# A change to a kernel

A Trainium2 kernel in raw Bass. Each change is traced through the code before it is run; then its result is given, and at the end why.

## The inputs

From the reference program:

~~~python
D_MODEL = 1024
BATCH = 1
SEQ = 256
DEPTH = 1
CHUNK = 64
MIX_WIDTH = D_MODEL
POOL_WIDTH = D_MODEL // 2
POOL_GROUPS = 4
POOL_GROUP_DIM = POOL_WIDTH // POOL_GROUPS
POOL_WINDOWS = (2, 4, 8, 16)
GDN_WIDTH = MIX_WIDTH - POOL_WIDTH
GDN_HEADS = 4
GDN_HEAD_DIM = GDN_WIDTH // GDN_HEADS
CONV_WIDTH = 4
D_FF = 4 * D_MODEL
EPS = 1e-6
IN_WIDTH = POOL_WIDTH + 4 * GDN_WIDTH + 2 * GDN_HEADS
DEPTH_2 = 2
N_MIXERS = 2
N_LAYERS_A = (DEPTH_2 + 1) // 2
N_LAYERS_B = DEPTH_2 // 2
SGU_BLOCK = 128
SGU_WIDTH = 2 * D_MODEL
SGU_GROUPS = 16
SGU_GROUP_DIM = SGU_WIDTH // SGU_GROUPS
RWKV_HEAD_DIM = 64
RWKV_HEADS = D_MODEL // RWKV_HEAD_DIM
DECAY_LORA = 64
AAA_LORA = 64
MV_LORA = 32
GATE_LORA = 128
FFN_HIDDEN = 4 * D_MODEL
RMS_EPS = 1e-6
LN_EPS = 1e-5
GN_EPS = 64e-5
_drawn_inputs = setup_inputs
def setup_inputs(seed=0):
    out = dict(first_inputs(seed))
    for name, value in second_inputs(seed + 1).items():
        if name != "x":
            out[name + "_2"] = value
    return out
def setup_inputs(seed=0):
    import zlib
    import numpy as np
    out = dict(_drawn_inputs(seed))
    spreads = {}
    factors = {'norm_mix': 2.822,
     'gdn_norm': 6.502,
     'norm_mlp': 3.088,
     'sgu_b_in_2': 4.931,
     'sgu_ln_g_2': 3.876,
     'sgu_ln_b_2': 8.0,
     'rwkv_w_lora_a_2': 8.0,
     'rwkv_w_lora_b_2': 8.0,
     'rwkv_a0_2': 5.141,
     'rwkv_ln_g_2': 5.074,
     'rwkv_ln_b_2': 8.0}
    for name, (base, spread) in spreads.items():
        noise = np.random.default_rng([zlib.crc32(name.encode()), seed]).standard_normal(out[name].shape)
        drawn = base * np.exp(spread * noise) if base else spread * noise
        out[name] = __import__('jax').numpy.asarray(drawn.astype(out[name].dtype))
    for name, factor in factors.items():
        out[name] = (out[name] * factor).astype(out[name].dtype)
    return out
~~~

## The kernel

This version passes the check below. Parts that the changes do not touch are left out, as marked.

~~~python
from contextlib import ExitStack
import concourse.bass as bass
import numpy as np
from concourse import mybir
F32 = mybir.dt.float32
F32R = mybir.dt.float32r
ALU = mybir.AluOpType
ACT = mybir.ActivationFunctionType
AX_X = mybir.AxisListType.X
P = 128
T = 256
D = 1024
KT = D // P
# ... lines 14 to 40 left out
for _name, _n in [
    ("norm_mix", 8), ("conv_w", 48), ("pool_scale", 4), ("gdn_norm", 1), ("norm_mlp", 8),
# ... lines 43 to 50 left out
CMATS = {}
# ... lines 52 to 77 left out
    def add(self, instruction):
        instruction.then_inc(self.semaphore, 1)
        self.n += 1
        return self.n
    def settle(self, n=None):
        self.engine.wait_ge(self.semaphore, self.n if n is None else n)
# ... lines 84 to 86 left out
def build_on(ctx, nc, dram, out, last_phase):
# ... lines 88 to 95 left out
    raw = [sb(f"raw{s}", [P, UNIT]) for s in range(RING)]
    whi = [sb(f"w_high{s}", [P, UNIT], F32R) for s in range(RING)]
    wlo = [sb(f"w_low{s}", [P, UNIT], F32R) for s in range(RING)]
    low_at = nc.sbuf_base - RING * UNIT * 4
    over_low = [nc.alloc_sbuf_tensor_at(f"sb_over_low{s}", [P, UNIT], F32, offset=low_at + 4 * UNIT * s)
                for s in range(RING)]
    x = sb("x", [P, KT, T])
    vec = sb("vectors", [P, NV])
    cm = sb("constants", [P, NCM])
    shared = sb("shared", [P, 3 * UNIT])
    at = nc.sbuf_base - 3 * UNIT * 4
    def place(name, offset, shape, dtype=F32):
        return nc.alloc_sbuf_tensor_at("sb_" + name, shape, dtype, offset=at + 4 * offset)
    act_parts = place("act_parts", 0, [P, 2, KT, T], F32R)
    act_hi, act_lo = act_parts[:, 0], act_parts[:, 1]
    hid_hi = place("hidden_high", 2 * UNIT, [P, 4, T], F32R)
    hid_lo = place("hidden_low", 2 * UNIT + 4 * T, [P, 4, T], F32R)
    over_act = place("over_act", 0, [P, 2 * UNIT])
    over_hid = place("over_hidden", 2 * UNIT, [P, UNIT])
    ARENA = 16896
    arena = sb("arena", [P, ARENA])
    arena_at = nc.sbuf_base - 4 * ARENA
    def in_arena(name, start, shape, dtype):
        return nc.alloc_sbuf_tensor_at("sb_" + name, shape, dtype, offset=arena_at + 4 * start)
    banks = ctx.enter_context(nc.psum_tensor("banks", [P, 4096], F32))
    bank = [banks[:, 512 * b:512 * b + 512] for b in range(8)]
    def carve(start, *shape):
        n = int(np.prod(shape))
        assert start + n <= ARENA, (start, n, ARENA)
        v = arena[:, start:start + n]
        if len(shape) == 2:
            v = v.rearrange("p (a b) -> p a b", b=shape[1])
        elif len(shape) == 3:
            v = v.rearrange("p (a b c) -> p a b c", b=shape[1], c=shape[2])
        return v
    def vcol(name, k=0, n=1):
        a = VECS[name][0]
        return vec[:, a + k:a + k + n]
    def cmat(name, k=0):
        a, n = CMATS[name]
        return cm[:, a + k * P:a + k * P + min(P, n)]
    def tap_weight(t, tap):
        wt = {0: 4, 1: 0, 2: 8}[t // 4] + t % 4
        return vcol("conv_w", 4 * wt + 3 - tap)
    ident, ones = cmat("ident"), sb("ones", [P, P])[:, :]
    f32 = lambda ap: ap.bitcast(F32)
    two = lambda ap: ap.rearrange("p (a b) -> p a b", a=2)
    def over(ap, n):
        return ap.rearrange("p (a b) -> p a b", a=1).broadcast_to([P, n, ap.shape[1]])
    half_of = lambda w, t: w[:, t * KT * P:t * KT * P + KT * P]
    landed = [sem(f"unit_landed{s}") for s in range(RING)]
    hi_done = sem("unit_high")
    lo_done = sem("unit_low")
    w_used = sem("unit_used")
    EXACT = range(U_WO - 1, U_WO)
    split_count = lambda u: u + 1 - sum(e <= u for e in EXACT)
    def landed_value(u):
        n = u // RING + 1
        return 16 * n
    act_chain, dve_chain, pool_chain = sem("act_chain"), sem("dve_chain"), sem("pool_chain")
    vec_in, cm_in, ab_in, wpool_in = (sem(n) for n in (
        "vectors_in", "constants_in", "ab_weights_in", "pool_weights_in"))
    x_in = [sem(f"x_in{h}") for h in range(2)]
    half_landed = [sem(f"half_landed{j}") for j in range(2)]
    hi_half, lo_half = sem("half_high"), sem("half_low")
    log_g = sem("log_decays_by_token")
    const_set, edges_set, blocks_set = sem("constants_set"), sem("edges_set"), sem("blocks_set")
    mx_diag, mx_base, mx_wide = sem("mixer_diagonals"), sem("mixer_base_inverted"), sem("mixer_wt_spread")
# ... lines 164 to 169 stand in the diff
    ss_done = sem("square_sums")
    r_done = sem("scales")
    x_done, x_tile = sem("residual"), sem("residual_last_but_one")
    X_MIX, X_FFN1, X_FIN, X_SGU, X_FFN2, X_RWKV, X_FFN3 = 0, 4, 8, 12, 16, 20, 24
    OUT_TILES = [(0, 1), (1, 2), (2, 4), (4, 6), (6, 8)]
    proj_out = sem("proj_taken")
    ab_ps, ab_col, rtok_ps = sem("ab_in_psum"), sem("gates_by_token"), sem("token_scales_in_psum")
    g_ready, gsum_ps, decay_done = sem("log_decays"), sem("decay_sums_in_psum"), sem("decays")
    decay_mask, at_done = sem("masked_decays"), sem("attention")
    conv_first, conv_done, silu_done = sem("first_tap"), sem("convolved"), sem("activated")
    box_sum = sem("trailing_sums")
    kqn_done, prod_ps = sem("keys_queries_normalised"), sem("products_in_psum")
    tr_ps, tr_done = sem("transposed_in_psum"), sem("transposed")
    pool_sum, pool_ps = sem("pooled"), sem("pool_mixed_in_psum")
    step_ps, step_sb = sem("step_in_psum"), sem("step_taken")
    z_done = sem("gate_z")
    lt_ready = sem("l_transposed")
    inv_lt, inv_x_ps, inv_x, inv_d_ps = (sem(n) for n in (
        "inv_level", "inv_x_psum", "inv_x", "inv_d_psum"))
    inv_wt, inv_t_ps, inv_w = sem("inv_wt"), sem("inv_t_psum"), sem("inv_w")
    h_hi, h_lo = sem("hidden_hi"), sem("hidden_lo")
    half_copied, unit_taken, x_added = sem("half_copied"), sem("ffn_unit_taken"), sem("ffn_part_added")
    last_tile = sem("ffn_last_tile_in_psum")
    acc_ps = sem("accumulated")
    out_used = sem("output_activation_used")
    sq_folded, sq_paired, sq_gathered = sem("squares_folded"), sem("squares_paired"), sem("squares_gathered")
    wo_done = sem("mixer_outputs_used")
    stored = sem("stored")
    MX = Buffers()
    MX.pre, MX.pre_v = carve(0, 8, T + 3), carve(14424, 4, T + 3)
    MX.WT, MX.mix = carve(0, 8, P), carve(1040, 4, T)
    MX.pu = carve(2072, 4, T + 16)
    MX.qkv = carve(3160, 12, T)
    MX.z, MX.box = carve(6232, 4, T), carve(6232, 4, T)
    MX.ET, MX.R = carve(7256, 8, P), carve(7256, 8, P)
    MX.AT = carve(8280, 8, P)
    MX.LT, MX.GS = carve(9304, 8, P), carve(9304, 8, P)
    MX.sq = carve(10328, KT, T)
    MX.rko = carve(11352, 4, T)
    MX.Vt = carve(12376, 8, P)
    by_32 = lambda o: carve(o, 8, 32)
    MX.L4, MX.X4, MX.X5 = by_32(10328), by_32(10584), by_32(10840)
    MX.W6, MX.X6 = carve(12376, 8, 64), carve(12888, 8, 64)
    MX.vn, MX.GO = carve(13400, 8, P), carve(13400, 4, P)
    MX.doubling = [carve(1040 + (T + 16) * i, T + 16) for i in range(2)]
    MX.Kd, MX.S = carve(14424, 4, P), carve(14936, 4, P)
    MX.qg = sb("keys_by_token", [P, 4, P])
    MX.rB = carve(15460, T)
    MX.wpool = carve(15716, 4, P)
    MX.wab = carve(16228, KT, 8)
    MX.s = [carve(16308 + 8 * i, CH, 4) for i in range(12)]
    MX.ab_t = carve(16404, T)[0:8, :]
    MX.B, MX.Wb = over_hid[:, 0:1024], arena[:, 12376:13400]
    MX.D = over_hid[:, 1024:2048]
    in_blocks = lambda v: v.rearrange("p (a b) -> p a b", b=32)
    MX.Wc, MX.E = in_blocks(over_hid[:, 0:1024]), in_blocks(over_hid[:, 1024:2048])
    halves_of = lambda v: v.rearrange("p (s r) -> p s r", s=2)[:, :, 0:512].rearrange("p s (a b) -> p s a b", b=32)
    MX.B16, MX.W16 = halves_of(over_hid[:, 0:1056]), halves_of(arena[:, 12376:13432])
    epst = sb("epsilons", [P, 6])
    wab_hi, wab_lo = sb("ab_high", [P, KT, 8], F32R), sb("ab_low", [P, KT, 8], F32R)
    ffn_v = [(dram["w_up"], dram["w_down"]),
             (dram["ffn_w1_0"], dram["ffn_w2_0"]),
             (dram["ffn_w1_1"], dram["ffn_w2_1"])]
    FFN_U = [U_FFN1, U_FFN2, U_FFN3]
    IN_COLS = [4, 5, 2, 3, 0, 1, 6, 7, 8, 9]
    CONV_UNITS = [0, 1, 2, 3, 6, 7]
    OUT_BANKS = [4, 5, 2, 3]
    FB = Buffers()
    FB.r, FB.h = carve(0, 2, T), carve(512, 2, T)
# ... lines 239 to 278 left out
    FFN_A = [A_FFN1, A_FFN2, A_FFN3]
# ... lines 280 to 380 left out
    def _(sp):
        def load(u, s, srcs, i=None, i_step=0):
            if i is None:
                if u - RING in EXACT:
                    sp.wait_ge(w_used, u - RING + 1)
                elif u >= RING:
# ... lines 387 to 423 left out
        for h in range(2):
            sp.dma_start(x[:, 4 * h:4 * h + 4, :], dram["x_t"][:, 4 * h:4 * h + 4, :]).then_inc(x_in[h], 16)
# ... lines 426 to 449 left out
        if on["rwkv"]:
            for q in range(3):
                for c in range(4):
# ... lines 453 to 459 left out
                    elif (q, c) == (1, 1):
# ... lines 461 to 473 left out
    def _(pool):
        chain = Chain(pool, pool_chain)
# ... lines 476 to 494 left out
                    dst = MX.doubling[d % 2]
                    chain.add(pool.tensor_tensor(dst[:, lo:], src[:, lo:], src[:, lo - w:T + 16 - w], ALU.add))
                    src = dst
                else:
                    pool.tensor_tensor(MX.box[:, g, :], src[:, 16:], src[:, 16 - w:T + 16 - w], ALU.add)\
                        .then_inc(box_sum, 1)
                    pool.wait_ge(box_sum, g + 1)
        def fold_squares(j):
            pool.wait_ge(sq_done, SQ[("ffn1", "ffn2", "ffn3")[j]] + 1)
            for n in (4, 2):
                chain.add(pool.tensor_tensor(FB.sq[:, 0:n, :], FB.sq[:, 0:n, :], FB.sq[:, n:2 * n, :], ALU.add))
                chain.settle()
            pool.tensor_tensor(FB.ss[j], FB.sq[:, 0, :], FB.sq[:, 1, :], ALU.add).then_inc(sq_folded, 1)
        if on["ffn1"]:
            fold_squares(0)
        if on["sgu"]:
            pool.wait_ge(sgu_in, 48)
            pool.memset(SG.ws[64:P, :, 0:64], 0.0).then_inc(mask_done, 1)
        if on["ffn2"]:
            fold_squares(1)
        if on["rwkv"]:
            pool.wait_ge(sq_done, SQ["rwkv"] + 2)
            chain.add(pool.tensor_tensor(RW.sq[:, 0:2, :], RW.sq[:, 0:2, :], RW.sq[:, 2:4, :], ALU.add))
            chain.settle()
            pool.tensor_tensor(RW.sq[:, 0, :], RW.sq[:, 0, :], RW.sq[:, 1, :], ALU.add).then_inc(sq_paired, 1)
            for k in range(KT):
                p = 8 * MIXES[5] + k
                pool.wait_ge(a_hi, A_RWKV + 16 + k + 1)
                pool.wait_ge(a_lo, A_RWKV + 16 + k + 1)
                pool.tensor_scalar(RW.XS[:, k, :], RW.H[:, k, 1:T + 1], RW.omm[:, p:p + 1], None, ALU.mult)\
                    .then_inc(xs_part, 1)
            pool.wait_ge(scaled, 8)
            chain.add(pool.memset(arena[:, 7176:8200], 0.0))
            chain.settle()
            pool.memset(arena[:, 7176:8200:NB + 1], 1.0).then_inc(base_set, 1)
            for k in range(KT):
                pool.wait_ge(xs_done, 16 + k + 1)
                pool.wait_ge(a_hi, A_RWKV + 24 + k + 1)
                pool.tensor_tensor(act_lo[:, k, :], RW.XS[:, k, :], f32(act_hi[:, k, :]), ALU.subtract)\
                    .then_inc(a_lo, 1)
            pool.wait_ge(w_used, U_WO)
            pool.memset(RW.W6[0:32, :, 32:64], 0.0).then_inc(w_corner, 1)
        if on["end"]:
            fold_squares(2)
            pool.wait_ge(sq_done, SQ["final"] + 2)
            pool.tensor_tensor(FB.sq[:, 0:2, :], FB.sq[:, 0:2, :], FB.sq[:, 2:4, :], ALU.add).then_inc(sq_paired, 1)
    @block.scalar
    def _(act):
        chain = Chain(act, act_chain)
        def high(u, i=None):
            s = u % RING
            if type(i) is int:
                u, i = u + 4 * i, None
            if i is None:
                act.wait_ge(landed[s], landed_value(u))
                if u >= RING:
                    act.wait_ge(w_used, u - RING + 1)
            else:
                act.wait_ge(landed[s], i * 16 + landed_value(u))
                act.wait_ge(w_used, i * 4 + (u - RING + 1))
            nc.scalar.activation(whi[s][:], raw[s][:], ACT.Copy).then_inc(hi_done, 1)
        def rsqrt_of_sums(dst, ps, n, eps=EPS):
            chain.add(nc.scalar.activation(dst, ps, ACT.Ln, scale=1.0 / n, bias=eps_col(eps)))
            chain.settle()
            return nc.scalar.activation(dst, dst, ACT.Exp, scale=-0.5)
        def eps_col(e):
            return {EPS: epst[:, 0:1], GN_EPS: epst[:, 1:2], LN_EPS: epst[:, 2:3]}[e]
        act.dma_start(vec[:], dram["vectors"]).then_inc(vec_in, 16)
# ... lines 563 to 571 stand in the diff
        def x_squares(h):
            hs = slice(4 * h, 4 * h + 4)
# ... lines 574 to 581 stand in the diff
        act.wait_ge(ab_in, 16)
        nc.scalar.activation(wab_hi[:], MX.wab[:], ACT.Copy).then_inc(ab_col, 1)
        act.wait_ge(ss_done, 1)
        act.wait_ge(const_set, 1)
        rsqrt_of_sums(MX.rB, bank[7][:, 0:T], D).then_inc(r_done, 1)
        s = MX.s
        def first_tap(i):
            act.wait_ge(proj_out, CONV_UNITS[i] + 1)
            for t in (2 * i, 2 * i + 1):
                pre = MX.pre[:, t, :] if t < 8 else MX.pre_v[:, t - 8, :]
                nc.scalar.activation(MX.qkv[:, t, :], pre[:, 3:T + 3], ACT.Copy, scale=tap_weight(t, 0))\
                    .then_inc(conv_first, 1)
        def silu(i):
            act.wait_ge(conv_done, 2 * i + 2)
            kq = MX.qkv[:, 2 * i:2 * i + 2, :]
            nc.scalar.activation(kq, kq, ACT.Silu).then_inc(silu_done, 1)
            if i < 4:
                act.wait_ge(silu_done, i + 1)
                nc.scalar.activation(MX.sq[:, 2 * i:2 * i + 2, :], kq, ACT.Square).then_inc(sq_done, 1)
        def scale_of(i):
            act.wait_ge(ss_done, 2 + i)
            rsqrt_of_sums(MX.sq[:, 2 * i:2 * i + 2, :], two(bank[4 + i % 2][:]), 1.0).then_inc(r_done, 1)
        eight = lambda ap: ap.rearrange("p (a b) -> p a b", a=8)
        def take_x(n, dst, src):
            act.wait_ge(inv_x_ps, n)
            nc.scalar.activation(dst, eight(src), ACT.Copy).then_inc(inv_x, 1)
        high(2)
        first_tap(0)
        high(3)
        silu(0)
        first_tap(1)
        high(4)
        silu(1)
        log_exp()
        act.wait_ge(ab_col, 4)
        chain.add(nc.scalar.activation(s[2], s[0], ACT.Abs))
        chain.add(nc.scalar.activation(s[5], s[1], ACT.Exp, scale=-1.0))
        chain.add(nc.scalar.activation(s[4][:, 0, :], vcol("a_log", 0, 4), ACT.Exp))
        chain.settle()
        chain.add(nc.scalar.activation(s[2], s[2], ACT.Exp, scale=-1.0))
        chain.settle()
        nc.scalar.activation(s[3], s[2], ACT.Ln, bias=1.0).then_inc(ab_col, 1)
        scale_of(0)
        scale_of(1)
        high(5)
        first_tap(2)
        for m in range(CH):
            act.wait_ge(gsum_ps, m + 1)
            nc.scalar.activation(MX.ET[:, 4 * m:4 * m + 4, :], bank[4 + m][:].rearrange("p (a b) -> p a b", a=4),
                                 ACT.Exp).then_inc(decay_done, 1)
        high(6)
        act.wait_ge(gsum_ps, 3)
        nc.scalar.activation(MX.qg[:], bank[7][:].rearrange("p (a b) -> p a b", a=4), ACT.Exp).then_inc(decay_done, 1)
        nc.scalar.activation(s[8].rearrange("p a b -> p (a b)"), bank[6][:, 20:28], ACT.Exp).then_inc(decay_done, 1)
        act.wait_ge(blocks_set, 2)
        act.wait_ge(lt_ready, 2)
        for b in range(4):
            rows = slice(32 * b, 32 * b + 32)
            last = nc.scalar.activation(in_blocks(MX.D)[rows, :, 0:8].rearrange("p i n -> p n i"),
                                        MX.LT[rows, :, 32 * b:32 * b + 32], ACT.Copy)
        last.then_inc(mx_diag, 1)
        act.wait_ge(blocks_set, 3)
        for b in range(0, P, 32):
            last = nc.scalar.activation(MX.L4[b:b + 16, :, 16:32], MX.LT[b:b + 16, :, b + 16:b + 32], ACT.Copy)
        last.then_inc(mx_l4, 1)
        first_tap(3)
        high(7)
# ... lines 649 to 653 left out
        for b in (0, 32):
            last = nc.scalar.activation(MX.W6[b:b + 32, :, b:b + 32],
                                        MX.Wc[b:b + 32, :, 0:8].rearrange("p c n -> p n c"), ACT.Copy)
# ... lines 657 to 661 left out
        for b in range(4):
            last = nc.scalar.activation(MX.WT[:, :, 32 * b:32 * b + 32],
                                        MX.E[:, :, 0:8].rearrange("p i n -> p n i"), ACT.Copy,
                                        scale=cm[:, CMATS["quads"][0] + b:CMATS["quads"][0] + b + 1])
        last.then_inc(mx_wide, 1)
        act.wait_ge(inv_d_ps, 2)
        nc.scalar.activation(MX.W6[32:64, :, 0:32], eight(bank[5][32:64, T:2 * T]), ACT.Copy).then_inc(inv_w, 1)
# ... lines 669 to 677 left out
        for m in range(CH):
            act.wait_ge(tr_ps, 2 + m)
            nc.scalar.activation(MX.Vt[:, 4 * m:4 * m + 4, :], bank[2 + m][:].rearrange("p (a b) -> p a b", a=4),
                                 ACT.Copy).then_inc(tr_done, 1)
# ... lines 682 to 686 left out
        nc.scalar.activation(MX.S[:], bank[7][:].rearrange("p (a b) -> p a b", a=4), ACT.Copy).then_inc(step_sb, 1)
        high(12)
        for g in range(NPOOL):
# ... lines 690 to 692 left out
            nc.scalar.activation(act_hi[:, g, :], two(bank[2 + g // 2][:])[:, g % 2, :], ACT.Copy,
                                 scale=vcol("pool_scale", g)).then_inc(a_hi, 1)
# ... lines 695 to 705 left out
        for h in range(NGDN):
            act.wait_ge(step_sb, 5 + h)
            nc.scalar.activation(act_hi[:, 4 + h, :], MX.mix[:, h, :], ACT.Copy).then_inc(a_hi, 1)
# ... lines 709 to 711 left out
        def mlp(j, next_high=lambda c: None):
            u0, xd, h0 = FFN_U[j], FFN_X[j], FFN_H[j]
            for k in range(KT):
# ... lines 715 to 717 left out
                elif j == 1:
                    if k == 0:
                        act.wait_ge(w_used, U_SGO)
                elif k in (0, 4):
                    act.wait_ge(wo_done, k // 4 + 1)
                elif k == 6:
                    act.wait_ge(w_used, u0)
                nc.scalar.activation(act_hi[:, k, :], x[:, k, :], ACT.Copy, scale=vcol(FFN_G[j], k)).then_inc(a_hi, 1)
# ... lines 726 to 731 left out
            def copy_half(m):
# ... lines 733 to 736 left out
                else:
# ... lines 738 to 740 left out
                    elif d >= 2:
                        act.wait_ge(x_added, 12 * j + min(d - 1, 12))
                    dst = FB.t[j][d % 2]
                nc.scalar.activation(dst, halves_at(FFN_BANK(m))[:, :, 1, :], ACT.Copy).then_inc(half_copied, 1)
            def hidden_high(m):
                i = FFN_ORDER[m][1]
                act.wait_ge(h_sq, 16 * j + i + 1)
                nc.scalar.activation(FB.slots[i % 4][:, 0], FB.h, ACT.Copy).then_inc(h_hi, 1)
            for m in range(len(FFN_ORDER) - 1):
# ... lines 750 to 758 left out
                if j == 1 and on["rwkv"] and m in (14, 18):
                    n = (m - 14) // 4
                    act.wait_ge(la_scaled, n + 1)
                    nc.scalar.activation(la_hi[n][:], RW.la_sc[n], ACT.Copy).then_inc(la_hi_done, 1)
# ... lines 763 to 766 left out
        def gating_high(c):
            act.wait_ge(g_done, 1)
            act.wait_ge(x_done, X_FFN1 + c + 1)
            for k in (2 * c, 2 * c + 1):
                nc.scalar.activation(act_hi[:, k, :], x[:, k, :], ACT.Copy, scale=SG.g[:, k:k + 1]).then_inc(a_hi, 1)
        def mixer_high(c):
            def parts():
                for k in (2 * c, 2 * c + 1):
                    nc.scalar.activation(h_hi2[:, k, 1:T + 1], x[:, k, :], ACT.Copy, scale=vcol("norm_mix_g1", k))\
                        .then_inc(a_hi, 1)
# ... lines 777 to 790 left out
        if on["sgu"]:
            nc.scalar.activation(SG.sq[0][:], x[:], ACT.Square).then_inc(sq_done, 1)
            high(U_SGU + 2)
            for k in range(KT):
                last = nc.scalar.activation(SG.sq[1][:, k, :], x[:, k, :], ACT.Square, scale=vcol("norm_final", k))
# ... lines 796 to 808 left out
            def gated_high(q):
# ... lines 810 to 813 left out
                nc.scalar.activation(hid_hi[:, 2 * s:2 * s + 2, :], SG.y[s][:], ACT.Copy).then_inc(h_hi, 1)
            for c in range(8):
                act.wait_ge(u_raw, c + 1)
                for t in range(2):
                    nc.scalar.activation(SG.U[:, 2 * c + t, :], SG.U[:, 2 * c + t, :], ACT.Gelu,
                                         bias=vcol("b_in_u", 2 * c + t)).then_inc(u_act, 1)
# ... lines 820 to 834 left out
        if on["rwkv"]:
# ... lines 836 to 838 left out
            def mix_part(q, k, xs):
                p = 8 * MIXES[3 + q] + k
                nc.scalar.activation(xs[:, k, :], RW.H[:, k, 1:T + 1], ACT.Copy, scale=RW.omm[:, p:p + 1])\
                    .then_inc(xs_part, 1)
            def mixed_high(q, k, xs):
# ... lines 844 to 846 left out
                elif q:
                    act.wait_ge(w_used, U_RKV + 4 * q)
                nc.scalar.activation(act_hi[:, k, :], xs[:, k, :], ACT.Copy).then_inc(a_hi, 1)
            def take_keys(c):
                act.wait_ge(w_used, U_RKV + c + 1)
                nc.scalar.activation(RW.K[:, 2 * c:2 * c + 2, :], two(bank[c % 2][:]), ACT.Copy).then_inc(k_taken, 1)
            def key_squares(c):
# ... lines 854 to 856 left out
                for t in range(2):
                    k = 2 * c + t
                    last = nc.scalar.activation(RW.a[:, k, :], RW.K[:, k, :], ACT.Square, scale=vcol("k_k", k))
                last.then_inc(ks_done, 1)
            def key_scales(c):
# ... lines 862 to 865 left out
                chain.add(nc.scalar.activation(ks, ks, ACT.Ln, scale=2.0 ** 20, bias=epst[:, 5:6]))
                chain.settle()
                nc.scalar.activation(ks, ks, ACT.Exp, scale=-0.5).then_inc(kn_done, 1)
            def gate_a(c):
                act.wait_ge(ag_ps, c + 1)
                for t in range(2):
                    k = 2 * c + t
                    last = nc.scalar.activation(RW.A[:, k, :], two(bank[AG_BANKS[c]][:])[:, t, :], ACT.Sigmoid,
                                                bias=vcol("a0", k))
                last.then_inc(ag_done, 1)
            def decays(k):
# ... lines 877 to 880 left out
                nc.scalar.activation(RW.PC[:, k:k + 2, :, :], ps, ACT.Exp, scale=-C_DECAY)
                nc.scalar.activation(RW.IP[:, k:k + 2, :, :], ps[:, :, :, 1:P + 1], ACT.Exp, scale=C_DECAY)\
                    .then_inc(cum_done, 2)
            def take_values(c):
                act.wait_ge(w_used, U_RKV + 8 + c + 1)
                nc.scalar.activation(RW.V[:, 2 * c:2 * c + 2, :], two(bank[c % 2][:]), ACT.Copy).then_inc(v_taken, 1)
            def values_by_token(c):
                act.wait_ge(vt_ps, c + 1)
                nc.scalar.activation(RW.vtok[:, :, c * 256:c * 256 + 256], two(bank[2 + c][:]), ACT.Copy)\
                    .then_inc(vt_done, 1)
            def diagonals(q):
# ... lines 892 to 894 left out
                for b in range(4):
                    rows = slice(32 * b, 32 * b + 32)
                    last = nc.scalar.activation(RW.DB[rows, :, 8 * q:8 * q + 8].rearrange("p i n -> p n i"),
                                                src[rows, :, 32 * b:32 * b + 32], ACT.Copy)
# ... lines 899 to 959 left out
            def take_x(q, l):
                act.wait_ge(inv_x_ps, XD + 2 * q + l + 1)
                act.wait_ge(inv_d_ps, XD + 2 * q + l - 1)
                if l == 0:
                    nc.scalar.activation(RW.X5[:], eight(bank[0][:, 0:T]), ACT.Copy).then_inc(inv_x, 1)
                else:
                    nc.scalar.activation(RW.X6[64:P, :, :], eight(bank[0][64:P, :]), ACT.Copy).then_inc(inv_x, 1)
            def take_w(q):
                act.wait_ge(inv_d_ps, XD + 2 * q + 1)
                nc.scalar.activation(RW.W6[32:64, :, 0:32], eight(bank[1][32:64, T:2 * T]), ACT.Copy).then_inc(inv_w, 1)
            def spread(dst, src, q, done):
                for b in range(4):
                    last = nc.scalar.activation(dst[:, :, 32 * b:32 * b + 32],
                                                src[:, :, 8 * q:8 * q + 8].rearrange("p i n -> p n i"), ACT.Copy,
                                                scale=cm[:, CMATS["quads"][0] + b:CMATS["quads"][0] + b + 1])
                last.then_inc(done, 1)
            def spread_w(q):
# ... lines 977 to 982 left out
                nc.scalar.activation(RW.W5[:], w, ACT.Copy).then_inc(wide_w, 1)
                for b in range(2):
                    rows = slice(32 * b, 32 * b + 32)
                    nc.scalar.activation(RW.W6[rows, :, rows], w[rows, :, :], ACT.Copy).then_inc(wide_w, 1)
# ... lines 987 to 993 left out
            def copied(p, name, dst, src):
                act.wait_ge(tail_ps, ps_at(p, name))
                nc.scalar.activation(dst, src, ACT.Copy).then_inc(tail_act, 1)
# ... lines 997 to 1001 left out
            def copy_rhs0(q):
                act.wait_ge(rhs_ps, q + 1)
                nc.scalar.activation(RW.RHS[:, 0:4, :], four(SIDES_BANK(q)[:, 0:T]), ACT.Copy)\
# ... lines 1005 to 1008 left out
            def output_high(ks):
                for k in ks:
                    act.wait_ge(out_done, k // 2 + 1)
                    nc.scalar.activation(act_hi[:, k, :], RW.R[:, k, :], ACT.Copy).then_inc(a_hi, 1)
            act.wait_ge(w_used, U_WO)
            act.wait_ge(pair_ps, 10)
            left = banks[:, 1024:2048].rearrange("p (a b) -> p a b", a=8)
            for b in (0, 64):
                last = nc.scalar.activation(RW.L5[b:b + 32, :, :], left[b:b + 32, :, b + 32:b + 64], ACT.Copy)
            last.then_inc(l_masked, 1)
            nc.scalar.activation(RW.L6[0:64, :, :], left[0:64, :, 64:P], ACT.Copy).then_inc(l_masked, 1)
            spread_w(0)
            for q in range(4):
                p = q - 1
                take_x(q, 0)
                take_w(q)
                take_x(q, 1)
                if q == 2:
                    high(U_WO + 3)
                if q:
                    copy_sa0(p)
                    copy_tok(p)
                if q < 3:
                    spread_w(q + 1)
                copy_rhs0(q)
                if q:
                    copy_rhs1(p)
                    copy_sa1(p)
                if q < 3:
                    spread_wt(q + 1)
                    if q:
                        group_norm_scale(p)
            output_high((0, 1))
            copy_sa0(3)
            copy_tok(3)
            output_high((2, 3))
            copy_rhs1(3)
            group_norm_scale(2)
            copy_sa1(3)
            act.wait_ge(inv_d_ps, XD + 8)
            output_high((4, 5))
            group_norm_scale(3)
            output_high((6, 7))
            if on["end"]:
                high(U_FFN3)
        if on["end"]:
            mlp(2)
            for c in range(3):
                act.wait_ge(x_done, X_FFN3 + c + 1)
                nc.scalar.activation(FB.sq[:, 2 * c:2 * c + 2, :], x[:, 2 * c:2 * c + 2, :], ACT.Square).then_inc(sq_done, 1)
            act.wait_ge(x_tile, 3)
            nc.scalar.activation(FB.sq[:, 6, :], x[:, 6, :], ACT.Square).then_inc(sq_done, 1)
            act.wait_ge(x_done, X_FFN3 + 4)
            nc.scalar.activation(FB.sq[:, 7, :], x[:, 7, :], ACT.Square).then_inc(sq_done, 1)
            act.wait_ge(ss_done, SS["final"] + 1)
            rsqrt_of_sums(FB.r2[2], bank[6][:, 0:T], D).then_inc(r_done, 1)
    @block.vector
    def _(dve):
        chain = Chain(dve, dve_chain)
        def low(u, i=None):
            s = u % RING
            dve.wait_ge(hi_done, split_count(u) if i is None else i * 4 + (u + 1))
            nc.vector.tensor_tensor(wlo[s][:], raw[s][:], f32(whi[s][:]), ALU.subtract).then_inc(lo_done, 1)
        nc.vector.memset(ones, 1.0)
        nc.vector.memset(epst[:, 0:1], EPS)
        nc.vector.memset(epst[:, 1:2], GN_EPS)
        nc.vector.memset(epst[:, 2:3], LN_EPS)
        nc.vector.memset(epst[:, 3:4], 1.0)
        nc.vector.memset(epst[:, 4:5], -1e-24)
# ... lines 1078 to 1086 stand in the diff
            dve.wait_ge(hi_done if t else hi_half, j + 1)
            nc.vector.tensor_tensor(half_of(wlo[j], t), half_of(raw[j], t), half_of(f32(whi[j][:]), t), ALU.subtract)\
                .then_inc(lo_done if t else lo_half, 1)
        low_half(0, 0)
        low_half(0, 1)
        dve.wait_ge(x_squared, 2)
        chain.add(nc.vector.tensor_tensor(MX.sq[:, 0:4, :], MX.sq[:, 0:4, :], MX.sq[:, 4:8, :], ALU.add))
        chain.settle()
        nc.vector.tensor_tensor(MX.sq[:, 0:2, :], MX.sq[:, 0:2, :], MX.sq[:, 2:4, :], ALU.add).then_inc(sq_done, 1)
        low_half(1, 0)
        low_half(1, 1)
        dve.wait_ge(ab_col, 1)
        nc.vector.tensor_tensor(wab_lo[:], MX.wab[:], f32(wab_hi[:]), ALU.subtract).then_inc(ab_col, 1)
        rB2 = over(MX.rB, 2)
        def take_pre(i):
            j = CONV_UNITS[i]
            dve.wait_ge(w_used, U_IN + j + 1)
            pre = MX.pre[:, 2 * i:2 * i + 2, :] if i < 4 else MX.pre_v[:, 2 * i - 8:2 * i - 6, :]
            nc.vector.tensor_tensor(pre[:, :, 3:T + 3], two(bank[j % 2][:]), rB2, ALU.mult).then_inc(proj_out, 1)
        def taps(i):
            dve.wait_ge(proj_out, CONV_UNITS[i] + 1)
            for tap in range(1, CONV):
                for t in (2 * i, 2 * i + 1):
                    if tap == 1:
                        dve.wait_ge(conv_first, t + 1)
                    else:
                        chain.settle(chain.n if tap == CONV - 1 and t % 2 else chain.n - 1)
                    pre = MX.pre[:, t, :] if t < 8 else MX.pre_v[:, t - 8, :]
                    ins = nc.vector.scalar_tensor_tensor(MX.qkv[:, t, :], pre[:, 3 - tap:3 - tap + T],
                                                         tap_weight(t, tap), MX.qkv[:, t, :], ALU.mult, ALU.add)
                    if tap < CONV - 1:
                        chain.add(ins)
                    else:
                        ins.then_inc(conv_done, 1)
        def take_pool(j):
            dve.wait_ge(w_used, U_IN + j + 1)
            nc.vector.tensor_tensor(MX.pu[:, 2 * (j - 4):2 * (j - 4) + 2, 16:T + 16], two(bank[j % 2][:]), rB2,
                                    ALU.mult).then_inc(proj_out, 1)
        def take_z(j):
            dve.wait_ge(w_used, U_IN + j + 1)
            nc.vector.tensor_tensor(MX.z[:, 2 * (j - 8):2 * (j - 8) + 2, :], two(bank[j % 2][:]), rB2, ALU.mult)\
                .then_inc(z_done, 1)
        eight = lambda ap: ap.rearrange("p (a b) -> p a b", a=8)
        def add_first_level():
            dve.wait_ge(inv_d_ps, 1)
            for dst, o in ((MX.Wc[:, 0:16, 0:8], P), (MX.E[:, 16:32, 0:8], 0)):
                by = eight(bank[4][:, o:o + P]).rearrange("p n j -> p j n")
                nc.vector.tensor_tensor(dst, dst, by, ALU.add).then_inc(inv_wt if o == 0 else inv_w, 1)
        def add_second_level():
            dve.wait_ge(inv_d_ps, 2)
            dve.wait_ge(mx_wide, 1)
            for b in (0, 64):
                ins = nc.vector.tensor_copy(MX.WT[b:b + 32, :, b + 32:b + 64], eight(bank[5][b:b + 32, 0:T]))
            ins.then_inc(inv_wt, 1)
        def add_third_level():
            dve.wait_ge(inv_d_ps, 3)
            nc.vector.tensor_copy(MX.WT[0:64, :, 64:P], eight(bank[4][0:64, :])).then_inc(inv_wt, 1)
        dve.wait_ge(r_done, 1)
        dve.wait_ge(edges_set, 1)
        take_pre(0)
        low(2)
        taps(0)
        take_pre(1)
        dve.wait_ge(ab_ps, 1)
        nc.vector.tensor_tensor(MX.ab_t, bank[6][0:8, 0:T], MX.rB[0:8, :], ALU.mult).then_inc(ab_col, 1)
        taps(1)
        dve.wait_ge(rtok_ps, 1)
        s = MX.s
        ab = bank[6][:, T:T + 16].rearrange("p (m c) -> p m c", m=CH)
        for m in range(CH):
            chain.add(nc.vector.tensor_tensor(s[0][:, m, :], ab[:, m, 0:4], vcol("dt_bias", 0, 4), ALU.add))
# ... lines 1158 to 1287 left out
        for g in range(NPOOL):
            dve.wait_ge(a_hi, A_OUT + 2 * (g // 2) + 2)
            nc.vector.scalar_tensor_tensor(act_lo[:, g, :], two(bank[2 + g // 2][:])[:, g % 2, :], vcol("pool_scale", g),
                                           f32(act_hi[:, g, :]), ALU.mult, ALU.subtract).then_inc(a_lo, 1)
# ... lines 1292 to 1296 left out
        for h in range(4):
            dve.wait_ge(r_done, 6 + h // 2)
            chain.add(nc.vector.scalar_tensor_tensor(MX.mix[:, h, :], two(bank[h // 2][:])[:, h % 2, :],
                                                     vcol("gdn_norm"), MX.rko[:, h, :], ALU.mult, ALU.mult))
            chain.settle()
            nc.vector.tensor_tensor(MX.mix[:, h, :], MX.mix[:, h, :], MX.z[:, h, :], ALU.mult).then_inc(step_sb, 1)
        for h in range(NGDN):
            dve.wait_ge(a_hi, A_OUT + 4 + h + 1)
            nc.vector.tensor_tensor(act_lo[:, 4 + h, :], MX.mix[:, h, :], f32(act_hi[:, 4 + h, :]), ALU.subtract)\
                .then_inc(a_lo, 1)
        def mlp_low(j, c):
            for k in (2 * c, 2 * c + 1):
                dve.wait_ge(x_done, FFN_X[j] + c + 1)
                dve.wait_ge(a_hi, FFN_A[j] + k + 1)
                nc.vector.scalar_tensor_tensor(act_lo[:, k, :], x[:, k, :], vcol(FFN_G[j], k), f32(act_hi[:, k, :]),
# ... lines 1312 to 1330 left out
        def gating_low(c):
            for k in (2 * c, 2 * c + 1):
                dve.wait_ge(x_done, X_FFN1 + c + 1)
                dve.wait_ge(a_hi, A_SGU + k + 1)
                nc.vector.scalar_tensor_tensor(act_lo[:, k, :], x[:, k, :], SG.g[:, k:k + 1], f32(act_hi[:, k, :]),
                                               ALU.mult, ALU.subtract).then_inc(a_lo, 1)
        def mixer_low(c):
# ... lines 1338 to 1340 left out
            for k in (2 * c, 2 * c + 1):
                dve.wait_ge(x_done, X_FFN2 + c + 1)
                dve.wait_ge(a_hi, A_RWKV + k + 1)
                nc.vector.scalar_tensor_tensor(h_lo2[:, k, 1:T + 1], x[:, k, :], vcol("norm_mix_g1", k),
                                               f32(h_hi2[:, k, 1:T + 1]), ALU.mult, ALU.subtract).then_inc(a_lo, 1)
        def mlp(j, after_sum=lambda c: None):
# ... lines 1347 to 1376 left out
            for m in range(len(FFN_ORDER) - 1):
# ... lines 1378 to 1392 left out
                if j == 1 and on["rwkv"]:
                    if m in (8, 12):
                        scale_lora((m - 8) // 4)
                    elif m in (16, 20):
# ... lines 1397 to 1435 left out
        def scale_lora(n):
            if n == 0:
                chain.add(nc.vector.tensor_scalar(RW.omm, vcol("mu", 0, 48), -1.0, 1.0, ALU.mult, ALU.add))
                chain.add(nc.vector.tensor_scalar(RW.omka, vcol("k_a", 0, 8), -1.0, 1.0, ALU.mult, ALU.add))
                chain.add(nc.vector.tensor_scalar(RW.kk1k, vcol("k_k", 0, 8), 1024.0, None, ALU.mult))
# ... lines 1441 to 1443 left out
            for m, a, b in ((3, 0, 64), (4, 64, P), (5, P, 2 * P)):
                mu = (RW.omm[:, 8 * m:8 * m + 8], vcol("mu", 8 * m, 8))[n].rearrange("p (k n) -> p k n", n=1)
# ... lines 1446 to 1455 left out
        if on["sgu"]:
# ... lines 1457 to 1471 left out
            def row_sums(q):
                dve.wait_ge(sgu_in, 48)
                dve.wait_ge(rs_ps, q + 1)
                for g in range(4 * q, 4 * q + 4):
                    last = nc.vector.scalar_tensor_tensor(SG.T[:, g, :], bank[4 + q % 2][:, (g % 4) * P:(g % 4) * P + P],
                                                          vcol("sgu_ln_b", g), SG.T[:, g, :], ALU.mult, ALU.add)
                last.then_inc(t_done, 1)
            def final_norm(k):
                ins = nc.vector.scalar_tensor_tensor(x[:, k, :], x[:, k, :], vcol("norm_final", k), r1, ALU.mult,
# ... lines 1481 to 1514 left out
            def gate(q):
# ... lines 1516 to 1519 left out
                for t in range(2):
                    g = 2 * q + t
                    chain.add(nc.vector.scalar_tensor_tensor(
                        two(SG.y[s][:, t, :]), two(two(bank[6 + s][:])[:, t, :]), vcol("sgu_ln_g", g),
# ... lines 1524 to 1569 left out
        if on["rwkv"]:
# ... lines 1571 to 1573 left out
            def mix(q, k, xs):
                mu = vcol("mu", 8 * MIXES[3 + q] + k)
# ... lines 1576 to 1578 left out
            def mixed_low(q, k, xs):
                dve.wait_ge(a_hi, A_RWKV + 8 * (q + 1) + k + 1)
                dve.wait_ge(xs_done, 8 * q + k + 1)
                nc.vector.tensor_tensor(act_lo[:, k, :], xs[:, k, :], f32(act_hi[:, k, :]), ALU.subtract)\
# ... lines 1583 to 1588 left out
            def key_factors(c):
# ... lines 1590 to 1596 left out
                for t in range(2):
                    k = 2 * c + t
                    chain.add(nc.vector.tensor_scalar(kf[:, t, :], RW.A[:, k, :], vcol("k_a", k),
# ... lines 1600 to 1620 left out
            def bonus_products(q):
# ... lines 1622 to 1624 left out
                for t in range(2):
                    k = 2 * q + t
                    last = nc.vector.scalar_tensor_tensor(RW.BON[:, t, :], RW.R[:, k, :], vcol("r_k", k),
# ... lines 1628 to 1634 left out
            for k in range(KT):
                nc.vector.scalar_tensor_tensor(RW.H[:, k, 1:T + 1], x[:, k, :], vcol("norm_mix_g1", k), RW.rB,
# ... lines 1637 to 1752 left out
            def gate(p):
                dve.wait_ge(yt_ps, p + 1)
                cs = slice(2 * p, 2 * p + 2)
                for t in range(2):
                    k = 2 * p + t
                    chain.add(nc.vector.tensor_scalar(RW.R[:, k, :], two(TAIL(p)[1][:])[:, t, :], vcol("rwkv_ln_g", k),
                                                      vcol("rwkv_ln_b", k), ALU.mult, ALU.add))
# ... lines 1760 to 1763 left out
            def output_low(ks):
                for k in ks:
                    dve.wait_ge(a_hi, A_WO + k + 1)
                    nc.vector.tensor_tensor(act_lo[:, k, :], RW.R[:, k, :], f32(act_hi[:, k, :]), ALU.subtract)\
# ... lines 1768 to 1838 left out
        if on["end"]:
            mlp(2)
            for k in range(KT):
                dve.wait_ge(sq_done, SQ["final"] + (k // 2 + 1 if k < 6 else k - 2))
                chain.add(nc.vector.tensor_scalar(x[:, k, :], x[:, k, :], vcol("final_norm_g", k), None, ALU.mult))
# ... lines 1844 to 1849 left out
    def _(pe):
# ... lines 1851 to 1854 left out
        def project(u, b, a0=None):
# ... lines 1856 to 1858 left out
            for t in range(2):
                for k in range(KT):
# ... lines 1861 to 1863 left out
                    last = split_matmul(bank[b][:, t * T:t * T + T], h[:, k, cs], l[:, k, cs], act_hi[:, k, :],
# ... lines 1865 to 1867 left out
        def quarter(u, b, n):
# ... lines 1869 to 1874 left out
            for k in range(4 * (n % 2), 4 * (n % 2) + 4):
                ins = split_matmul(bank[b][:, t * T:t * T + T], h[:, k, cs], l[:, k, cs], act_hi[:, k, :],
# ... lines 1877 to 1879 left out
        def project_by_tile(u, b, tile_used, a0=None):
# ... lines 1881 to 1883 left out
            for k in range(KT):
                for t in range(2):
                    cs = slice(t * P, t * P + P)
                    ins = split_matmul(bank[b][:, t * T:t * T + T], h[:, k, cs], l[:, k, cs], act_hi[:, k, :],
# ... lines 1888 to 1890 left out
        def project_low_last(u, b, a0):
# ... lines 1892 to 1895 left out
            for k, cs, dst, t in parts:
                pe.wait_ge(a_hi, a0 + k + 1)
                nc.tensor.matmul(dst, l[:, k, cs], act_hi[:, k, :], start=k == 0 and t == 0, stop=False,
                                 skip_group_check=True)
                nc.tensor.matmul(dst, h[:, k, cs], act_hi[:, k, :], start=False, stop=False, skip_group_check=True)
# ... lines 1901 to 1917 left out
        def first(j):
            for t in range(2):
                h, l = (half_of(w[j], t).rearrange("p (k n) -> p k n", k=KT) for w in (whi, wlo))
                if j == 0 and t == 0:
                    pe.wait_ge(hi_half, 1)
                    for k in range(KT):
                        pe.wait_ge(a_lo, A_MIX + k + 1)
                        nc.tensor.matmul(bank[0][:, 0:T], h[:, k, :], act_hi[:, k, :], start=k == 0, stop=False)
                        nc.tensor.matmul(bank[0][:, 0:T], h[:, k, :], act_lo[:, k, :], start=False, stop=False)
                    pe.wait_ge(lo_half, 1)
                    for k in range(KT):
                        nc.tensor.matmul(bank[0][:, 0:T], l[:, k, :], act_hi[:, k, :], start=False, stop=k == KT - 1)
                    continue
                pe.wait_ge(lo_done if t else lo_half, j + 1)
                for k in range(KT):
                    ins = split_matmul(bank[j][:, t * T:t * T + T], h[:, k, :], l[:, k, :], act_hi[:, k, :],
# ... lines 1934 to 1940 left out
        pe.wait_ge(x_in[0], 16)
# ... lines 1942 to 1947 left out
        for k in range(KT):
            ins = split_matmul(bank[6][0:8, 0:T], wab_hi[:, k, :], wab_lo[:, k, :], act_hi[:, k, :], act_lo[:, k, :],
# ... lines 1950 to 2128 left out
        def mixed_out(c, ks, done=None):
# ... lines 2130 to 2132 left out
            for k in ks:
                pe.wait_ge(a_lo, A_OUT + k + 1)
                for t in range(2):
                    cs = slice(t * P, t * P + P)
                    ins = split_matmul(bank[OUT_BANKS[c]][:, t * T:t * T + T], h[:, k, cs], l[:, k, cs],
                                       act_hi[:, k, :], act_lo[:, k, :], start=k == 0 and t == 0, stop=k == KT - 1, skip_group_check=True)
                if k == KT - 1:
                    ins.then_inc(w_used, 1)
                elif c == 3:
# ... lines 2142 to 2231 left out
        if on["sgu"]:
# ... lines 2233 to 2248 left out
            for c in range(8):
# ... lines 2250 to 2255 left out
                for m in range(CH):
                    ms = slice(m * P, m * P + P)
                    for j in range(4):
                        k = 4 * half + j
                        if g == 0 and m == 0:
                            if k == 0:
                                pe.wait_ge(unit_taken, 31)
                            pe.wait_ge(a_lo, A_SGU + k + 1)
                        ins = split_matmul(bank[2 * (g % 2) + m][:], act_hi[:, k, ms], act_lo[:, k, ms], h[:, j, :],
# ... lines 2265 to 2305 left out
        if on["rwkv"]:
# ... lines 2307 to 2314 left out
            def small_products(k):
                pe.wait_ge(a_lo, A_RWKV + k + 1)
# ... lines 2317 to 2333 left out
            def project_exact(u, b):
# ... lines 2335 to 2338 left out
                for c in range(4):
# ... lines 2340 to 2346 left out
                    elif u == U_WO - 1:
                        ins.then_inc(values_read, 1)
            def unit(n):
                if n >= 2:
                    pe.wait_ge((k_taken, r_taken, v_taken)[(n - 2) // 4], (n - 2) % 4 + 1)
                a0 = A_RWKV + 8 * (1 + n // 4)
# ... lines 2353 to 2381 left out
            def cumulate(k):
                if k in (0, 1):
                    pe.wait_ge(ld_done, 4)
                elif k in (2, 3):
# ... lines 2386 to 2422 left out
            def diagonal_pairs(c):
# ... lines 2424 to 2427 left out
                elif c == 1:
# ... lines 2429 to 2509 left out
            def first_solution(p):
# ... lines 2511 to 2515 left out
                elif p:
# ... lines 2517 to 2652 left out
            def project_out(c, ks):
# ... lines 2654 to 2656 left out
                for t in range(2):
                    for k in ks:
                        pe.wait_ge(a_lo, A_WO + k + 1)
                        cs = slice(t * P, t * P + P)
                        ins = split_matmul(bank[c][:, t * T:t * T + T], h[:, k, cs], l[:, k, cs], act_hi[:, k, :],
# ... lines 2662 to 2695 left out
def kernel(**inputs):
# ... lines 2697 to 2704 left out
    columns = {
        "norm_mix": tiles(a["norm_mix"][0]), "conv_w": conv, "pool_scale": tiles(a["pool_scale"][0]),
# ... lines 2707 to 2754 left out
~~~

## The check

Each version is built for the chip and then run in the instruction-level simulator with its race detector on. The run must end, and the outputs must be finite and agree with the reference within bounds. A version can fail by a data race, a semaphore race, a deadlock, NaN or inf, wrong values, a read of memory that it has not written, or a refusal by the build. The simulator fills memory that was never written with NaN and refuses most reads of bytes that still belong to an earlier tile.

## Change 1, to the kernel above

~~~diff
--- before.py
+++ after.py
@@ -164,6 +164,7 @@
     mx_l4, mx_w6, x_squared = sem("mixer_l_below"), sem("mixer_w_upper"), sem("x_squared")
     a_hi = sem("activation_high")
     a_lo = sem("activation_low")
+    HIGH_BY_ACT = 5
     A_MIX, A_OUT, A_FFN1, A_SGU, A_FFN2, A_RWKV = 0, 8, 16, 24, 32, 40
     A_WO, A_FFN3 = A_RWKV + 32, A_RWKV + 40
     sq_done = sem("squares")
@@ -563,9 +564,9 @@
         log_exp = lambda: nc.scalar.preload_act_table_set("natural_log_exp_and_others")
         log_exp()
         act.wait_ge(vec_in, 16)
-        for k in range(KT):
+        for k in range(HIGH_BY_ACT):
             act.wait_ge(x_in[k // 4], 16)
-            nc.scalar.activation(act_hi[:, k, :], x[:, k, :], ACT.Copy, scale=vcol("norm_mix", k)).then_inc(a_hi, 1)
+            nc.scalar.activation(act_hi[:, k, :], x[:, k, :], ACT.Copy, scale=vcol("norm_mix", k))                .then_inc(a_hi, 1 if k < HIGH_BY_ACT - 1 else 1 + KT - HIGH_BY_ACT)
         def high_half(j, t):
             act.wait_ge(landed[j] if t else half_landed[j], 16)
             nc.scalar.activation(half_of(whi[j], t), half_of(raw[j], t), ACT.Copy).then_inc(hi_done if t else hi_half, 1)
@@ -574,8 +575,8 @@
             nc.scalar.activation(MX.sq[:, hs, :], x[:, hs, :], ACT.Square).then_inc(x_squared, 1)
         high_half(0, 0)
         act.dma_start(MX.wab[:], dram["w_in_gates"]).then_inc(ab_in, 16)
+        high_half(0, 1)
         x_squares(0)
-        high_half(0, 1)
         x_squares(1)
         high_half(1, 0)
         high_half(1, 1)
@@ -1078,9 +1079,15 @@
         nc.vector.memset(epst[:, 5:6], 1e-24 * 2.0 ** 20).then_inc(const_set, 1)
         dve.wait_ge(vec_in, 16)
         nc.vector.tensor_tensor(SG.g[:], vcol("norm_final", 0, 8), vcol("norm_mix_g0", 0, 8), ALU.mult).then_inc(g_done, 1)
+        dve.wait_ge(x_in[1], 16)
+        for k in range(HIGH_BY_ACT, KT):
+            chain.add(nc.vector.tensor_scalar(act_hi[:, k, :], x[:, k, :], vcol("norm_mix", k), None, ALU.mult))
         for k in range(KT):
-            dve.wait_ge(x_in[k // 4], 16)
-            dve.wait_ge(a_hi, A_MIX + k + 1)
+            if k < HIGH_BY_ACT:
+                dve.wait_ge(x_in[k // 4], 16)
+                dve.wait_ge(a_hi, A_MIX + k + 1)
+            elif k == HIGH_BY_ACT:
+                chain.settle()
             nc.vector.scalar_tensor_tensor(act_lo[:, k, :], x[:, k, :], vcol("norm_mix", k), f32(act_hi[:, k, :]),
                                            ALU.mult, ALU.subtract).then_inc(a_lo, 1)
         def low_half(j, t):
~~~

### Trace

1. The diff, hunk by hunk.
   - Hunk 1 adds `HIGH_BY_ACT = 5`.
   - Hunk 2 shortens the ScalarE loop that writes `act_hi[:, k, :]` from 8 trips to 5. The fifth trip now increments `a_hi` by `1 + KT - HIGH_BY_ACT` = 4.
   - Hunk 3 moves `high_half(0, 1)` ahead of `x_squares(0)` on ScalarE. It touches `landed[0]`, `hi_done`, `whi[0]`, `MX.sq` and `x_squared`.
   - Hunk 4 puts `wait_ge(x_in[1], 16)` on VectorE and three `tensor_scalar` writes of `act_hi` tiles 5, 6 and 7, counted on `dve_chain`. In the loop writing `act_lo`, trips 0–4 keep their two waits, trip 5 calls `chain.settle()`, and trips 6 and 7 have no wait.

2. Count of `a_hi`. Trips k = 0, 1, 2, 3 add 1 each (values 1, 2, 3, 4), and k = 4 adds 4 (value 8). The previous total was 8 as well, and `A_OUT = 8`, so the next phase starts from the same base. The waits `A_MIX + k + 1` for k = 0..4 ask for 1..5. The request for 5 is met only when the value jumps from 4 to 8, on completion of tile 4. All printed `a_hi` increments of this phase come from ScalarE, so no different increment can meet these waits. An increment above 1 on a ScalarE instruction is already used in `.then_inc(cum_done, 2)`.

3. The value 8 no longer says that tiles 5–7 are written. Does any reader trust it for that?
   - VectorE reads `f32(act_hi[:, k, :])` for k = 5..7 without consulting `a_hi`.
   - TensorE in `first(j)` uses `pe.wait_ge(a_lo, A_MIX + k + 1)` before reading `act_hi[:, k, :]`. For k = 5 that is `a_lo >= 6`.
   - The sixth `a_lo` increment comes from the `scalar_tensor_tensor` at k = 5, issued after the settle. For k = 7 it is the eighth increment, after the same settle.
   - For k = 2, `a_lo >= 3` follows a VectorE wait on `a_hi >= 3`, so the ScalarE write is covered through that wait.
   - The `project_low_last` body waits on `a_hi` with `a0 + k + 1`. Its calls are left out. A later call in this phase would come after `first` has already seen `a_lo >= 8` on the same TensorE stream.
   - TensorE lines 1942 to 1947 are left out.

4. The settle. `Chain.add` attaches `then_inc(self.semaphore, 1)` and raises `n`. No printed `chain.add` on VectorE precedes this point: the memsets, `const_set` and `g_done` do not use it. Three adds give n = 3, and at k = 5 `settle()` waits `dve_chain >= 3`. The Trainium skill's VectorE page states that the pipeline drain does not make a same-engine read-after-write safe and that a semaphore does. This wait supplies that semaphore before the first read of tile 5. Tiles 6 and 7 are covered by the same value, since 3 requires all three increments. Trips 0–4 run earlier and read only the ScalarE tiles.

5. Later uses of `dve_chain`. The next `chain.add` is the fold of `MX.sq[:, 0:4, :]`, n = 4, followed by a settle for 4. `taps` uses `chain.n` and `chain.n - 1`, which are relative. All targets shift by 3 together with the count, so the extra adds leave no early wait.

6. Inputs of the new writes. `x[:, 5..7, :]` is in the second half, loaded by `x_in[h]` with h = 1. VectorE waits for the full 16 just before the loop. `vcol("norm_mix", k)` needs the vectors, and `dve.wait_ge(vec_in, 16)` stands above it. For k = 0..3 the low loop still waits on `x_in[0]`, so moving the `x_in[1]` wait forward does not drop the first one.

7. The shorter ScalarE loop also carried the `x_in` waits for `x_squares`, whose body has none of its own. Does `x_squares(1)`, reading x tiles 4–7, lose its order behind the DMA? Trip k = 4 executes `act.wait_ge(x_in[4 // 4], 16)`, that is `x_in[1]`. With five trips, that wait remains ahead of the squares. With four trips it would have vanished.

8. Operands of the new instruction. `tensor_scalar(out, in, vcol, None, ALU.mult)` has the same form as the final-norm line `x[:, k, :], x[:, k, :], vcol("final_norm_g", k), None, ALU.mult`. Shapes are [128, 256] with a [128, 1] fp32 pointer scalar, all in SBUF from partition 0. The F32R output type already comes from VectorE in `act_lo` and `wlo`. The high part is therefore written through the F32R view. The low part is the product minus what was actually stored, so the split keeps its sum.

9. Other accesses to the bytes of `act_hi` 5–7. ScalarE no longer writes them in this phase. The next printed writer is `act_hi[:, 4 + h, :]` for the mixer outputs, after `step_sb >= 5 + h`, which VectorE increments later in its own stream. Three disjoint VectorE tiles do not overlap one another or ScalarE tiles 0–4.

10. Hunk 3. ScalarE now waits `landed[0] >= 16` before either square, where previously it waited for it between them. Could something behind the squares feed the landing? VectorE performs both `low_half(0, ...)` calls before waiting `x_squared >= 2`, and both squares were already required there. `high_half(0, 1)` writes the second half of `whi[0]`, and the squares write `MX.sq`, so no bytes are shared. The order `hi_half`, then `hi_done`, for unit 0 is unchanged, and `dve.wait_ge(hi_done if t else hi_half, j + 1)` counts as before. The load lines of the SP queue are partly left out; no printed line there waits on `x_squared`.

11. Could the earlier `x_in[1]` wait close a cycle? The two x transfers are issued in adjacent trips of one loop with no wait between them. Nothing VectorE has postponed (`a_lo` 1..4) stands between the two issues. ScalarE needs only `x_in` and `vec_in` for its five tiles. TensorE merely starts later.

12. Weighing. No fault follows from the printed lines. The riskiest new access is the VectorE read of `act_hi` tiles 5–7 just after its own writes, under an `a_hi` count that already says 8. `chain.settle()` at k = 5 closes it for VectorE, and `pe.wait_ge(a_lo, A_MIX + k + 1)` closes it for TensorE. The forecast is that the version passes; the remaining doubt lies in left-out waits on `a_hi`.

Verdict before the run: it passes the check (chance of passing: 90 in 100).

### Result

The version passed the check.

## Why change 1 passed

A near version failed with a data race:

~~~text
RaceCondition: Single-core race (core 0)
READ(sb_act_parts_53) without proper synchronization with prior op WRITE(sb_act_parts_53) which is Activation instruction #88, but this READ is only synchronized with Activation instructions through #86.
Prior Instruction I-689 : ACT Activation wait:S[unit_used]>=10 out=[dt.float32r@sb_act_parts_53_set:[[4096, 128], [1, 256]]] in=[dt.float32@banks_set+1024:[[4096, 128], [1, 256]], 0, dt.float32@sb_vectors_set+56:[[269, 128], [1, 1]], 0] func=ActivationFunctionType.Copy  update:S[activation_high]++1
[cut]
~~~

From that version to this one:

~~~diff
--- before.py
+++ after.py
@@ -166,6 +166,5 @@
     a_lo = sem("activation_low")
     HIGH_BY_ACT = 5
-    A_MIX = 0
-    A_OUT, A_FFN1, A_SGU, A_FFN2, A_RWKV = (HIGH_BY_ACT + 8 * i for i in range(5))
+    A_MIX, A_OUT, A_FFN1, A_SGU, A_FFN2, A_RWKV = 0, 8, 16, 24, 32, 40
     A_WO, A_FFN3 = A_RWKV + 32, A_RWKV + 40
     sq_done = sem("squares")
@@ -568,5 +567,5 @@
         for k in range(HIGH_BY_ACT):
             act.wait_ge(x_in[k // 4], 16)
-            nc.scalar.activation(act_hi[:, k, :], x[:, k, :], ACT.Copy, scale=vcol("norm_mix", k)).then_inc(a_hi, 1)
+            nc.scalar.activation(act_hi[:, k, :], x[:, k, :], ACT.Copy, scale=vcol("norm_mix", k))                .then_inc(a_hi, 1 if k < HIGH_BY_ACT - 1 else 1 + KT - HIGH_BY_ACT)
         def high_half(j, t):
             act.wait_ge(landed[j] if t else half_landed[j], 16)
~~~

The riskiest place is the pair of counters `a_hi` and `a_lo`, which share one table of bases. ScalarE now writes only five high tiles in the first phase, while VectorE still increments `a_lo` eight times. The increment `1 if k < HIGH_BY_ACT - 1 else 1 + KT - HIGH_BY_ACT` brings `a_hi` to 1+1+1+1+4 = 8, so `A_OUT = 8` remains right for both.

The near version left `a_hi` at 5 and set `A_OUT` to 5. Its `a_hi` waits still matched, but `pe.wait_ge(a_lo, A_OUT + k + 1)` in `mixed_out` asked for 6, 7, 8 at k = 0, 1, 2, all already met by the first phase's 8. The message names the unprotected write: `banks` offset 1024 is bank 2, and `vectors` offset 56 is the first `pool_scale` column (8 + 48 columns precede it), so it is `act_hi[:, 0, :]` at g = 0. The reader is not named; likely it is TensorE in `mixed_out`. With base 8 that wait needs 9, which only the new low tile supplies.

The rule comes from the code: one base may serve two semaphores in waits of the same form, base + k + 1, only if both advance equally before it. Tiles 5–7 themselves are ordered by `chain.settle()` and then by the `a_lo` waits.

On a chip. No chip run of this version is shown, and a pass in the simulator leaves that open.

The trace in hindsight. The forecast was right. Step 2 decided it: 4 + 4 = 8 keeps `A_OUT = 8` as the base, and step 3 counts the eighth `a_lo` increment after the settle. The trace did not say that the same `A_OUT` also offsets waits on `a_lo`, which is the break the near version shows. Step 3 on the `project_low_last` calls rested on left-out lines and a guess at their order, and step 10 on the SP queue rested on left-out lines. The pass settles both for the simulator, along with the left-out waits on `a_hi` that step 12 doubted.

To carry over. When some of a phase's increments move off one semaphore, list every wait using a later phase's base constant, on all semaphores that share it, and check that each counter still reaches the base and does not exceed it before that later phase.
